# A change to a kernel

A Trainium2 kernel in raw Bass. Each change is traced through the code before it is run; then its result is given, and at the end why.

## The inputs

From the reference program:

~~~python
D_MODEL = 1024
BATCH = 1
SEQ = 512
DEPTH = 2
POOL_WIDTH = D_MODEL // 4
FOURIER_WIDTH = D_MODEL // 4
ATTN_WIDTH = D_MODEL // 2
POOL_WINDOWS = (2, 4, 8, 16)
N_POOL_GROUPS = len(POOL_WINDOWS)
POOL_GROUP_DIM = POOL_WIDTH // N_POOL_GROUPS
N_FOURIER_GROUPS = 4
FOURIER_GROUP_DIM = FOURIER_WIDTH // N_FOURIER_GROUPS
ATTN_HEADS = 4
ATTN_HEAD_DIM = ATTN_WIDTH // (2 * ATTN_HEADS)
ATTN_V_DIM = 2 * ATTN_HEAD_DIM
Q_BLOCK = 128
D_FF = 2816
IN_COLS = POOL_WIDTH + FOURIER_WIDTH + 3 * ATTN_WIDTH
NORM_EPS = 1e-6
HEAD_DIM = 64
N_HEADS_MOBA = 6
N_HEADS_DIL = 6
N_HEADS_MEM = 4
D_MOBA = N_HEADS_MOBA * HEAD_DIM
D_DIL = N_HEADS_DIL * HEAD_DIM
D_MEM = N_HEADS_MEM * HEAD_DIM
D_MIX = D_MOBA + D_DIL + D_MEM
D_IN = 4 * D_MOBA + 4 * D_DIL + 2 * D_MEM
N_MEM = 256
MOBA_BLOCK = 256
MOBA_TOPK = 3
MOBA_Q_CHUNK = 32
DIL_PATTERNS = ((128, 1), (512, 4), (2048, 16))
ROPE_THETA = 10000.0
EPS = 1e-6
_drawn_inputs = setup_inputs
def setup_inputs(seed=0):
    out = dict(first_inputs(seed))
    for name, value in second_inputs(seed + 1).items():
        if name != "x":
            out[name + "_2"] = value
    return out
def setup_inputs(seed=0):
    import zlib
    import numpy as np
    out = dict(_drawn_inputs(seed))
    spreads = {}
    factors = {'mem_2': 2.718, 'norm_g_2': 8.0, 'mem_norm_g_2': 8.0, 'qk_g_2': 8.0}
    for name, (base, spread) in spreads.items():
        noise = np.random.default_rng([zlib.crc32(name.encode()), seed]).standard_normal(out[name].shape)
        drawn = base * np.exp(spread * noise) if base else spread * noise
        out[name] = __import__('jax').numpy.asarray(drawn.astype(out[name].dtype))
    for name, factor in factors.items():
        out[name] = (out[name] * factor).astype(out[name].dtype)
    return out
~~~

## The kernel

This version passes the check below. Parts that the changes do not touch are left out, as marked.

~~~python
from contextlib import ExitStack
import math
import numpy as np
import concourse.bass as bass
from concourse import mybir
F32 = mybir.dt.float32
F32R = mybir.dt.float32r
ALU = mybir.AluOpType
ACT = mybir.ActivationFunctionType
AX_X = mybir.AxisListType.X
P = 128
D = 1024
T = 512
KB = D // P
TB = T // P
LAYERS = 2
FF = 2816
FB = FF // P
PANEL = 2048
LO_PARTS = 4
EPS = 1e-6
MASKED = -1e30
UP_PANELS = FB
DOWN_PANELS = FB // 2
FFN_PANELS = UP_PANELS + DOWN_PANELS
MIX_PANELS = 12
OUT_PANELS = 4
LAYER1_PANELS = 2 * FFN_PANELS + MIX_PANELS + OUT_PANELS
GROUPS = 8
LAYER2_PANELS = 2 * GROUPS + OUT_PANELS
BASE2 = LAYERS * LAYER1_PANELS
ALL_PANELS = BASE2 + LAYERS * LAYER2_PANELS
SPARE_PANELS = 2
DOWN_ORDER = [4, 5, 6, 7, 0, 1, 2, 3]
DONE_ORDER = [0, 1, 4, 6, 7, 5, 2, 3]
WARM = 6
X_PAIRS = [0, 4, 6, 2]
SUM_BANK = 4
MEAN_BLOCK = 3
HEADS1 = 4
UNITS1 = HEADS1 * TB
SLOPES = [2.0 ** (-8.0 * (i + 1) / HEADS1) for i in range(HEADS1)]
PAD = 8
WINDOWS = (2, 4, 8, 16)
TOE = 2 * T - P
G_FFN1, G_MIX, G_FFN2, G_POOL, G_HEAD, G_KEEP, G_LAM, NV1 = 0, 8, 16, 24, 26, 30, 31, 32
G_NORM, G_MEM, G_QK, NV2 = 0, 8, 16, 32
C_ID, C_MEAN, C_HALF, C_HEAD = range(4)
NC = 4 * P + 1
MIX_ORDER = (
# ... lines 51 to 61 left out
MIX_UNITS = [(kind, c, i % 4 if i < BEFORE1 else 2 + c, ends) for i, (kind, c, ends) in enumerate(MIX_ORDER)]
MEAN_STEPS = {UNITS1 - 4: 0, UNITS1 - 2: 1, UNITS1 + 1: 2, UNITS1 + 5: 3}
MEAN_BANKS = (2, 3, 2, 3)
FILL_STEPS = {5: 20, 7: 21, 8: 22, 9: 23, 10: 24, 11: 25}
NORM_STEPS = {UNITS1 + 1: 0, UNITS1 + 2: 1, UNITS1 + 4: 2, UNITS1 + 7: 3}
WHOLE = ("q", "k", "v")
NORMED = ("a", "f")
NU = len(MIX_UNITS)
NORMED_BEFORE = [sum(u[0] in NORMED for u in MIX_UNITS[:i]) for i in range(NU + 1)]
SPLIT_BEFORE = [sum(u[0] not in WHOLE for u in MIX_UNITS[:i]) for i in range(NU + 1)]
READY_BEFORE = [sum(u[3] is None for u in MIX_UNITS[:i]) for i in range(NU + 1)]
READY1 = READY_BEFORE[NU]
STEPS = 8
MEM_UNITS = 2 * TB
GROUP_PAIRS = GROUPS - 2
UNITS2 = MEM_UNITS + GROUP_PAIRS * TB
class Stage:
    def __init__(self, l, gi, branch):
        self.l, self.gi, self.branch = l, gi, branch
        self.memory = branch is None
        self.last = gi == GROUPS - 1
        if self.memory:
            self.every, self.widths = 1, [256] * MEM_UNITS
            self.u0, self.outs0 = UNITS2 * l, GROUPS * l
        else:
            self.every, self.widths = 2, [P * (b + 1) for b in range(TB)]
            self.u0 = UNITS2 * l + MEM_UNITS + TB * (gi - 2)
            self.outs0 = GROUPS * l + gi
LAG_ATT = 1
LAG_TR = 2
LAG_OUT = 3
LAG_Y = 4
Y_ORDER = [6, 7, 0, 1, 2, 3, 4, 5]
def lagged(here, before, s, lag):
    i = s - lag
    stage = here if i >= 0 else before
    i %= STEPS
    if stage is None or s - lag >= STEPS or i % stage.every:
        return None
    return stage, i // stage.every
def ends_group(u):
    return u % TB == TB - 1
def run_stages(l, step, producer, last=None, tail=None):
    before = None
    for gi in range(1, GROUPS):
        here = Stage(l, gi, None if gi == 1 else (gi - 2) // 3)
        produce = producer(l, gi) if gi + 1 < GROUPS else last
        for s in range(STEPS):
            step(here, before, s, produce)
        before = here
    for s in range(LAG_Y):
        step(None, before, s, tail)
# ... lines 114 to 151 left out
def build(nc, x, mem, stream, vecs, consts, dist, masks, recip, rope, out):
    ctx = ExitStack()
    with ctx:
        def sb(name, shape, dt=F32, stack=ctx):
            return stack.enter_context(nc.sbuf_tensor(name, shape, dt))
        def sem(name):
            return ctx.enter_context(nc.semaphore(name))
# ... lines 159 to 166 left out
        first.close()
        mix = ExitStack()
        q_sb = sb("q_sb", [P, HEADS1, T], F32, mix)
        k_sb = sb("k_sb", [P, HEADS1, T], F32, mix)
# ... lines 171 to 179 left out
        prob1 = sb("prob1", [P, 2, 2, T], F32, mix)
        pool = ExitStack()
        rec_sb = sb("rec_sb", [P, 2, T], F32, pool)
        apad = sb("apad", [P, 2, T + 2 * PAD], F32, pool)
        win = sb("win", [P, 2, T + 2 * PAD], F32, pool)
        pool.close()
        att1 = sb("att1", [P, 2, T], F32, mix)
        at_sb = sb("at_sb", [P, TB, T], F32, mix)
        mix.close()
        two = ExitStack()
        memn = sb("memn", [P, KB, 256], F32, two)
        vp = sb("vp", [P, TB, 2, P], F32, two)
# ... lines 192 to 196 left out
        att2 = sb("att2", [P, 2, T], F32, two)
        over = ExitStack()
        mh_hi = sb("mh_hi", [P, KB, 256], F32R, over)
        over.close()
        pt = sb("pt", [P, 2, TB, T], F32, two)
        mh_lo = sb("mh_lo", [P, KB, 256], F32R, two)
# ... lines 203 to 205 left out
        prob2 = sb("prob2", [P, 2, T], F32, two)
        two.close()
        sb("region", [P, 2 * FB * T])
        w_hi = sb("w_hi", [P, 2, PANEL], F32R)
        w_lo = sb("w_lo", [P, 2, PANEL], F32R)
        h_hi = sb("h_hi", [P, KB, T], F32R)
        h_lo = sb("h_lo", [P, KB, T], F32R)
        x_sb = sb("x_sb", [P, KB, T])
        raw = sb("raw", [P, 2, PANEL])
        cst = sb("cst", [P, NC])
        vec_sb = sb("vec_sb", [P, LAYERS * (NV1 + NV2) + KB + 8])
        v1_all = vec_sb[:, 0:LAYERS * NV1]
        v2_all = vec_sb[:, LAYERS * NV1:LAYERS * (NV1 + NV2)]
        fin_g = vec_sb[:, LAYERS * (NV1 + NV2):LAYERS * (NV1 + NV2) + KB]
        lam_sb = vec_sb[0:64, LAYERS * (NV1 + NV2) + KB:LAYERS * (NV1 + NV2) + KB + 8]
        fin_sq = sb("fin_sq", [P, KB])
        fin_g2 = sb("fin_g2", [P, KB])
        nlam_all = sb("nlam_all", [P, LAYERS])
        mem_rstd = sb("mem_rstd", [P, 256])
        scale2 = sb("scale2", [P, T])
        eps2 = sb("eps2", [P, T])
        sq = sb("sq", [P, 2, T])
        ms = sb("ms", [P, 2, T])
        guess = sb("guess", [P, 2, T])
        newt = sb("newt", [P, 2, T])
        hraw = sb("hraw", [P, 2, T])
        mx = sb("mx", [P, 2, 2])
        nmx = sb("nmx", [P, 2, 2])
        ssum = sb("ssum", [P, 2, 2])
        rsum = sb("rsum", [P, 2, 2])
        tok_rstd = sb("tok_rstd", [P, TB])
        tick = sb("tick", [P, 2])
        eps = cst[:, NC - 1:NC]
        def const(i):
            return cst[:, i * P:(i + 1) * P]
        ps = ctx.enter_context(nc.psum_tensor("ps", [P, 8, 512], F32))
        in_x = [sem(f"in_x{i}") for i in range(len(X_PAIRS))]
        in_cst = sem("in_cst")
        in_small = sem("in_small")
        in_mix = sem("in_mix")
        in_two = sem("in_two")
        raw_ready = [sem("raw_ready0"), sem("raw_ready1")]
        hi_split = sem("hi_split")
        lo_split = sem("lo_split")
        panel_done = sem("panel_done")
        x_ready = sem("x_ready")
        square_ready = sem("square_ready")
        square_sum = sem("square_sum")
        mean_ready = sem("mean_ready")
        guess_ready = sem("guess_ready")
        h_ready = sem("h_ready")
        h_hi_ready = sem("h_hi_ready")
# ... lines 258 to 287 left out
        s_oms = sem("s_oms")
        s_oraw = sem("s_oraw")
        s_oguess = sem("s_oguess")
        s_y = sem("s_y")
        h_free = sem("h_free")
        mem_sq = sem("mem_sq")
        mem_sum = sem("mem_sum")
        mem_guess = sem("mem_guess")
        mem_normed = sem("mem_normed")
        memh_ready = sem("memh_ready")
        chunk_ready = sem("chunk_ready")
        hn_in = sem("hn_in")
        hn_mm = sem("hn_mm")
        hn_ms = sem("hn_ms")
        hn_rot = sem("hn_rot")
        xs_ready = sem("xs_ready")
        turned = sem("turned")
        hn_guess = sem("hn_guess")
        hn_out = sem("hn_out")
        v_in = sem("v_in")
        v_tr = sem("v_tr")
        v_thi = sem("v_thi")
        g_in = sem("g_in")
        t_scores, t_max, t_exp, t_att, t_tr, t_thi = (
            sem(f"t_{n}") for n in ("scores", "max", "exp", "att", "tr", "thi"))
        t_rsum = sem("t_rsum")
        t_o = sem("t_o")
        t_y = sem("t_y")
        y_ready = sem("y_ready")
        stored = sem("stored")
        block = ctx.enter_context(nc.Block())
        units1 = [(h, b) for h in range(HEADS1) for b in range(TB)]
        @block.sync
        def _(sp):
            sp.dma_start(raw[:, 0, :], stream[0]).then_inc(raw_ready[0], 16)
            for i, m in enumerate(X_PAIRS):
                sp.dma_start(x_sb[:, m:m + 2, :], x.rearrange("p (k n) -> p k n", k=KB)[:, m:m + 2, :]).then_inc(in_x[i], 16)
# ... lines 325 to 331 left out
            def turn(l, gi, j):
                rot = 12 * l + 2 * (gi - 2) + j
                sp.wait_ge(xs_ready, rot + 1)
                if rot:
                    sp.wait_ge(hn_rot, rot)
                for i in range(4):
                    o, n = 32 * i, 32 * (i ^ 1)
                    sp.dma_start(hraw[o:o + 32, 1, :], xs[n:n + 32, j, :]).then_inc(turned, 16)
# ... lines 340 to 351 left out
        def _(gp):
            with gp.Fori(0, (ALL_PANELS + SPARE_PANELS) // 2) as i:
                for s in range(2):
                    for part in range(LO_PARTS):
                        if part % 2 == 0:
                            gp.wait_ge(hi_split, 4 * i + 2 * s + part // 2 + 1)
                        c = slice(PANEL // LO_PARTS * part, PANEL // LO_PARTS * (part + 1))
                        gp.tensor_tensor(w_lo[:, s, c], raw[:, s, c], w_hi[:, s, c].bitcast(F32),
                                         ALU.subtract).then_inc(lo_split, 1)
        @block.tensor
        def _(pe):
            def three(dst, l_hi, l_lo, r_hi, r_lo, first, last):
                pe.matmul(dst, l_hi, r_hi, start=first, stop=False)
                pe.matmul(dst, l_hi, r_lo, start=False, stop=False)
                return pe.matmul(dst, l_lo, r_hi, start=False, stop=last)
            def panel(p):
                pe.wait_ge(lo_split, LO_PARTS * (p + 1))
            def part(p, q):
                pe.wait_ge(lo_split, LO_PARTS * p + q + 1)
            def first_panel(n, p, s):
                part(p, 0)
                pe.wait_ge(x_ready, 8 * n + 2)
                w = [t[:, s, :].rearrange("p (k g n) -> p k g n", k=KB, g=2) for t in (w_hi, w_lo)]
                for i, k in enumerate(DONE_ORDER):
                    if i in (2, 3):
                        part(p, i)
                    pe.wait_ge(h_ready, 8 * n + i + 1)
                    for g in range(2):
                        mm = three(ps[:, g, :], w[0][:, k, g, :], w[1][:, k, g, :],
                                   h_hi[:, k, :], h_lo[:, k, :], i == 0, i == KB - 1)
                mm.then_inc(panel_done, 1)
            def square_mean(n):
                pe.wait_ge(square_sum, n + 1)
                pe.matmul(ps[:, SUM_BANK, :], const(C_MEAN), sq[:, 0, :], start=True, stop=True).then_inc(mean_ready, 1)
            def up(p, c, s, n=None):
                panel(p)
                w = [t[:, s, :].rearrange("p (k g n) -> p k g n", k=KB, g=2) for t in (w_hi, w_lo)]
                for k in range(KB):
                    if n is not None and k == MEAN_BLOCK:
                        if n == 0:
                            pe.wait_ge(in_cst, 16)
                        square_mean(n)
                    for g in range(2):
                        mm = three(ps[:, 2 * (c % 2) + g, :], w[0][:, k, g, :], w[1][:, k, g, :],
                                   h_hi[:, k, :], h_lo[:, k, :], k == 0, k == KB - 1)
                mm.then_inc(panel_done, 1)
            def down(p, d, s, F, first=False, last=False):
                panel(p)
                w = [t[:, s, :].rearrange("p (f n) -> p f n", f=2) for t in (w_hi, w_lo)]
# ... lines 401 to 410 left out
            def feed_forward(n, F, p0, odd):
                first_panel(n, p0, odd)
                up(p0 + 1, 1, 1 - odd, n)
                def two_up(i):
                    for c in range(2):
                        pe.wait_ge(gate_up_out, FB * F + 2 * i + c - 1)
                        up(p0 + 2 * i + c, c, (odd + c) % 2)
                if n == 0:
                    two_up(1)
                    pe.wait_ge(mem_sq, 2)
                    pe.matmul(ps[:, 5, 0:256], const(C_MEAN), mem_sqs[:, 0, 0:256],
                              start=True, stop=True).then_inc(mem_sum, 1)
                with pe.Fori(2 if n == 0 else 1, FB // 2) as i:
                    two_up(i)
# ... lines 425 to 427 left out
                for d in range(1, DOWN_PANELS):
                    pe.wait_ge(hid_ready, FB * F + (FB if d == DOWN_PANELS - 1 else FB - 2))
                    down(pd + d, d, (odd + d) % 2, F, last=(d == DOWN_PANELS - 1))
            def project_out(p0, odd, ready, order=range(KB), begun=(0, 0, 0, 0), frees=False):
                for j in range(OUT_PANELS):
                    for g in range(2):
# ... lines 434 to 446 left out
            def project(j, g, s, k, i):
                w = [t[:, s, :].rearrange("p (k g n) -> p k g n", k=KB, g=2) for t in (w_hi, w_lo)]
                return three(ps[:, DONE_ORDER[2 * j + g], :], w[0][:, i, g, :], w[1][:, i, g, :],
                             h_hi[:, k, :], h_lo[:, k, :], i == 0, i == KB - 1)
            def mixer1(l, n, p0):
                lo0 = NU * l
                def finish(i, mm):
                    mm.then_inc(unit_ready if MIX_UNITS[i][3] is None else panel_done, 1)
                def free_bank(i):
                    pe.wait_ge(unit_lo, lo0 + i - 3)
                def feature_major(i, j):
                    w = [t[:, (j + 1) % 2, :].rearrange("p (k g n) -> p k g n", k=KB, g=2) for t in (w_hi, w_lo)]
                    for g in range(2):
                        if i + g >= 4:
                            free_bank(i + g)
                        for k in range(KB):
                            if g == 0 and k % 2 == 0:
                                part(p0 + j, k // 2)
                            mm = three(ps[:, MIX_UNITS[i + g][2], :], w[0][:, k, g, :], w[1][:, k, g, :],
                                       h_hi[:, k, :], h_lo[:, k, :], k == 0, k == KB - 1)
                        finish(i + g, mm)
                    return i + 2
# ... lines 469 to 505 left out
                def yf(p, e, c, ts):
                    w = [t[:, e, :].rearrange("p (t n) -> p t n", t=TB) for t in (w_hi, w_lo)]
                    s = slice(256 * c + P * e, 256 * c + P * e + P)
                    for t in ts:
                        if c == 0:
                            part(p, t)
                        mm = three(ps[:, 2 + c, :], fc_hi[:, t, s], fc_lo[:, t, s],
                                   w[0][:, t, :], w[1][:, t, :], e == 0 and t == 0, e == 1 and t == TB - 1)
                    return mm
# ... lines 515 to 557 left out
                for s in range(UNITS1 + 6):
# ... lines 559 to 587 left out
                    if s in MEAN_STEPS:
# ... lines 589 to 594 left out
                        pe.matmul(ps[:, MEAN_BANKS[h], :], const(C_HEAD), sq[:, h % 2, :],
                                  start=True, stop=True).then_inc(s_osum, 1)
                    fill(s)
                project_out(p0 + MIX_PANELS, 1, lambda k: pe.wait_ge(s_y, HEADS1 * l + k - 3),
                            begun=(KB - 1, KB - 1, 0, 0), frees=True)
            def chunk_slices(s):
                return [t[:, s, :].rearrange("p (k g n) -> p k g n", k=KB, g=2) for t in (w_hi, w_lo)]
            def mem_chunk(c, p, act_hi, act_lo, width):
                w = chunk_slices(c // 2)
                for k in range(KB):
                    if c % 2 == 0 and k % 2 == 0:
                        part(p + c // 2, k // 2)
                    mm = three(ps[:, c, 0:width], w[0][:, k, c % 2, :], w[1][:, k, c % 2, :],
                               act_hi[:, k, :], act_lo[:, k, :], k == 0, k == KB - 1)
                mm.then_inc(panel_done if c % 2 else chunk_ready, 1)
            def head_mean(G, j, width):
                pe.wait_ge(hn_in, 2 * G + j + 1)
                pe.matmul(ps[:, 5 + 2 * j, 0:width], const(C_HALF), sq[:, j, 0:width],
                          start=True, stop=True).then_inc(hn_mm, 1)
            def scores(stage, u):
                b, w = u % TB, slice(0, stage.widths[u])
                c = slice(P * b, P * b + P)
                for h in range(2):
                    r = slice(64 * h, 64 * h + 64)
                    if stage.memory:
                        q, k = mq[r, u // TB, c], km[r, u // TB, w]
                    else:
                        q, k = qk[r, 0, c], qk[r, 1, w]
                    mm = pe.matmul(ps[:, h, w], q, k, start=True, stop=True)
                return mm
            def outputs(stage, u):
                kbs = 2 if stage.memory else TB
                for kb in range(kbs):
                    for h in range(2):
                        r = slice(64 * h, 64 * h + 64)
                        if stage.memory:
                            c, v = slice(0, T), vm[:, kb, u // TB, h, r]
                        else:
                            c, v = slice(P * kb, T), vp[:, kb, h, r]
                        mm = pe.matmul(ps[r, 5, c], v, pt[:, h, kb, c], start=kb == 0, stop=kb == kbs - 1)
                return mm
            def attention_step(here, before, s, produce):
# ... lines 637 to 656 left out
                if unit:
# ... lines 658 to 663 left out
                    for h in range(2):
                        for kb in range(stage.widths[u] // P):
# ... lines 666 to 668 left out
                            else:
                                dst, src = ps[:, 2 + h, P * kb:P * kb + P], att2[:, h, P * kb:P * kb + P]
                            mm = pe.transpose(dst, src, const(C_ID))
                    mm.then_inc(t_tr, 1)
                if produce:
                    produce(s)
                if here and not here.memory and s == 3:
                    pe.wait_ge(v_in, 7 * here.l + here.gi)
                    pe.wait_ge(t_y, GROUPS * here.l + here.gi)
                    for tb in range(TB):
                        mm = pe.transpose(ps[:, 5, P * tb:P * tb + P],
                                          hraw[:, 0, P * tb:P * tb + P], const(C_ID))
                    mm.then_inc(v_tr, 1)
            def pieces(p, c, bank, ks):
                w = chunk_slices(p % 2)
                for k in ks:
                    if c == 0 and k % 2 == 0:
                        part(p, k // 2)
                    mm = three(ps[:, bank, :], w[0][:, k, c, :], w[1][:, k, c, :],
                               h_hi[:, k, :], h_lo[:, k, :], k == 0, k == KB - 1)
                if KB - 1 in ks:
                    mm.then_inc(panel_done if c else chunk_ready, 1)
            def producer(l, gi):
                base = BASE2 + LAYER2_PANELS * l
                G = GROUPS * l + gi + 1
                p_gv = base + 2 * (gi + 1) + 1
                p_qk = base + 2 * (gi + 2)
                more = gi + 2 < GROUPS
                halves = [range(KB // 2), range(KB // 2, KB)]
                quarters = [range(KB // 4 * i, KB // 4 * (i + 1)) for i in range(4)]
                def mean(j):
                    pe.matmul(ps[:, 7, :], const(C_HALF), sq[:, j, :], start=True, stop=True).then_inc(hn_mm, 1)
                def step(s):
                    if gi == 1 and s == 0:
                        pieces(p_gv - 1, 1, 4, range(KB))
                    if s == 0 and not more:
                        pe.wait_ge(xs_ready, 12 * l + 2 * (gi - 1) + 1)
                    if s == 2:
                        pe.wait_ge(hn_in, 2 * G + 2)
                    if not more:
                        pieces(p_gv, s // 4, (6, 4)[s // 4], quarters[s % 4])
                    elif s < 4:
                        pieces(p_gv, s // 2, (7, 4)[s // 2], halves[s % 2])
                    else:
                        if s == 6:
                            pe.wait_ge(v_in, 7 * l + gi + 1)
                        pieces(p_qk, s // 2 - 2, (6, 4)[s // 2 - 2], halves[s % 2])
                    if s == 2:
                        if more:
                            pe.wait_ge(gate_raw, 7 * l + gi + 1)
                        mean(0)
                    if s == 3:
                        pe.wait_ge(hn_ms, 2 * G + 1)
                        mean(1)
                return step
            def stack2(l):
# ... lines 725 to 735 left out
                pe.wait_ge(square_sum, n + 1)
                mm = pe.matmul(ps[:, 6, :], const(C_MEAN), y[:, 0, :], start=True, stop=True)
                if l == 0:
                    mm = pe.matmul(ps[:, 4, :], const(C_MEAN), prob2[:, 1, :], start=True, stop=True)
                mm.then_inc(mean_ready, 1)
                mem_chunk(1, p0 + 2, h_hi, h_lo, T)
# ... lines 742 to 747 left out
                for c in range(2):
                    for tb in range(2):
                        mm = pe.transpose(ps[:, 4, 256 * tb + P * c:256 * tb + P * c + P],
                                          hraw[:, c, P * tb:P * tb + P], const(C_ID))
                mm.then_inc(v_tr, 1)
                mem_chunk(3, p0 + 2, h_hi, h_lo, T)
# ... lines 754 to 756 left out
                def tail(s):
                    if s > 3:
                        return
                    g = s // 2
                    if s == 0:
                        pe.wait_ge(t_max, UNITS2 * (l + 1))
                    for i in range(4) if s % 2 == 0 else range(4, KB - 1):
                        part(p0 + 2 * GROUPS, i // 2)
                        pe.wait_ge(y_ready, 8 * l + i + 1)
                        project(0, g, 0, Y_ORDER[i], i)
                def beside_last(s):
                    if s >= 2:
                        part(p0 + 2 * GROUPS + 1, s // 2 - 1)
                        pe.wait_ge(y_ready, 8 * l + s - 1)
                        for g in range(2):
                            project(1, g, 1, Y_ORDER[s - 2], s - 2)
# ... lines 773 to 779 left out
            pe.matmul(ps[:, 7, 0:4], newt[0:64, 0, 0:P], ms[0:64, 0, 0:4],
                      start=True, stop=True).then_inc(lam_mm, 1)
            for l in range(LAYERS):
                p0 = LAYER1_PANELS * l
# ... lines 784 to 790 left out
        def _(act):
            def split_half(s, half):
                c = slice(PANEL // 2 * half, PANEL // 2 * (half + 1))
                act.activation(w_hi[:, s, c], raw[:, s, c], ACT.Copy).then_inc(hi_split, 1)
            def split(p, s):
                act.wait_ge(raw_ready[s], 8 * (p - s) + 16)
                for half in range(2):
                    split_half(s, half)
            def split_after(p, s):
                act.wait_ge(panel_done, p + 1)
                split(p + 2, s)
            def guesses(src, width, done):
                w = slice(0, width)
                act.activation(guess[:, 0, w], src, ACT.Abs_reciprocal_sqrt, bias=eps)
                act.activation(ms[:, 0, w], src, ACT.Identity, bias=eps)
                act.drain()
                act.activation(newt[:, 0, w], guess[:, 0, w], ACT.Square).then_inc(done, 1)
            def pair_guesses(width):
                w = slice(0, width)
                act.activation(guess[:, :, w], ms[:, :, w], ACT.Abs_reciprocal_sqrt)
                act.drain()
                act.activation(newt[:, :, w], guess[:, :, w], ACT.Square).then_inc(hn_guess, 1)
            def gain1(l, at):
                return v1_all[:, NV1 * l + at:NV1 * l + at + KB]
            def gained(n, gain, last_panel=None, odd=0, h_used=False, begin=False, first_up=None):
                def square(i):
                    slot = (sq[:, 0, :], sq[:, 1, :], hraw[:, 0, :], hraw[:, 1, :],
                            ps[:, 4, :], ps[:, 6, :], ps[:, 7, :], ps[:, 5, :])[i]
                    act.activation(slot, x_sb[:, DONE_ORDER[i], :], ACT.Square).then_inc(square_ready, 1)
                def high(i):
                    m = DONE_ORDER[i]
                    act.activation(h_hi[:, m, :], x_sb[:, m, :], ACT.Copy,
                                   scale=gain[:, m:m + 1]).then_inc(h_hi_ready, 1)
# ... lines 824 to 854 left out
            def gained2(n, gain, last_panel, h_used):
                def square(i):
                    act.activation(y[:, i, :], x_sb[:, DONE_ORDER[i], :], ACT.Square).then_inc(square_ready, 1)
                def high(i):
                    m = DONE_ORDER[i]
                    act.activation(h_hi[:, m, :], x_sb[:, m, :], ACT.Copy,
                                   scale=gain[:, m:m + 1]).then_inc(h_hi_ready, 1)
# ... lines 862 to 870 left out
                for i in range(KB - 2, KB):
                    square(i)
            def feed_forward(F, p0, odd, before_two=False):
                def two_silu(i, begun=0):
                    for e in range(2):
                        if e >= begun:
                            split_after(p0 + 2 * i + e, (odd + e) % 2)
                        act.wait_ge(gate_in, FB * F + 2 * i + e + 1)
                        act.activation(hraw[:, e, :], hraw[:, e, :], ACT.Silu).then_inc(silu_ready, 1)
                two_silu(0, 1)
                if F == 0:
                    act.wait_ge(in_two, 16)
                    act.activation(mem_sqs[:], mem_sb[:], ACT.Square).then_inc(mem_sq, 1)
                    two_silu(1)
                    two_silu(2)
# ... lines 886 to 888 left out
                    act.drain()
                    act.activation(newt[:, 1, 0:256], guess[:, 1, 0:256], ACT.Square).then_inc(mem_guess, 1)
                with act.Fori(3 if F == 0 else 1, FB // 2) as i:
                    two_silu(i)
# ... lines 893 to 899 left out
            def mixer1(l, p0):
# ... lines 901 to 930 left out
                def head_bias(h):
                    if h >= 2:
                        act.wait_ge(s_max, 2 * (UNITS1 * l + TB * (h - 1)))
                    act.activation(bias[:, h % 2, :], dist_sb[:], ACT.Copy, scale=SLOPES[h]).then_inc(bias_ready, 1)
                def head_mean(h):
                    act.wait_ge(s_osum, HEADS1 * l + h + 1)
                    if h >= 2:
                        act.wait_ge(s_y, HEADS1 * l + h - 1)
                    act.activation(ms[:, h % 2, :], ps[:, MEAN_BANKS[h], :], ACT.Identity, bias=eps).then_inc(s_oms, 1)
                def head_guess(h):
                    act.drain()
                    act.activation(guess[:, h % 2, :], ms[:, h % 2, :], ACT.Abs_reciprocal_sqrt)
                    act.drain()
                    act.activation(newt[:, h % 2, :], guess[:, h % 2, :], ACT.Square).then_inc(s_oguess, 1)
                u0 = UNITS1 * l
                act.wait_ge(in_mix, 32 * l + 32)
                head_bias(0)
                act.wait_ge(unit_lo, NU * l + BEFORE1)
                for s in range(UNITS1 + 7):
                    if s - 1 in FILL_STEPS:
                        unit_high(FILL_STEPS[s - 1])
                    if s >= 6 and (s - 6) % TB == TB - 1 and s - 6 < UNITS1:
                        h = (s - 6) // TB
                        act.wait_ge(s_o, 2 * (HEADS1 * l + h + 1))
                        if h >= 2:
                            act.wait_ge(s_osum, HEADS1 * l + h - 1)
                        act.activation(sq[:, h % 2, :], ps[:, 6 + h % 2, :], ACT.Square).then_inc(s_osq, 1)
                    if s - 1 in MEAN_STEPS:
                        h = MEAN_STEPS[s - 1]
# ... lines 960 to 988 left out
                        if ends is not None:
                            split_after(p0 + ends, (ends + 1) % 2)
                    if s == 4:
                        split_after(p0 + 9, 0)
                for j in range(OUT_PANELS - 1):
                    split_after(p0 + MIX_PANELS + j, (j + 1) % 2)
            def head_norm_in(j, bank, width, gain):
                w = slice(0, width)
                g = v2_all[:, bass.ds(gain, 1)]
                act.activation(xs[:, j, w], ps[:, bank, w], ACT.Copy, scale=g)
                act.activation(sq[:, j, w], ps[:, bank, w], ACT.Square).then_inc(hn_in, 1)
            def mean_square(i, j, bank, width):
                w = slice(0, width)
                act.wait_ge(hn_mm, i + 1)
                act.activation(ms[:, j, w], ps[:, bank, w], ACT.Identity, bias=eps).then_inc(hn_ms, 1)
            def query_out(l, gi):
                G = GROUPS * l + gi
                act.wait_ge(chunk_ready, 2 * G + 1)
                act.activation(sq[:, 0, :], ps[:, 6, :], ACT.Square).then_inc(hn_in, 1)
                act.wait_ge(hn_out, G)
                act.activation(xs[:, 0, :], ps[:, 6, :], ACT.Copy,
                               scale=v2_all[:, bass.ds(NV2 * l + G_QK + 2 * gi, 1)]).then_inc(xs_ready, 1)
            def key_out(l, gi):
                p = BASE2 + LAYER2_PANELS * l + 2 * gi
                act.wait_ge(panel_done, p + 1)
                act.activation(xs[:, 1, :], ps[:, 4, :], ACT.Copy,
                               scale=v2_all[:, bass.ds(NV2 * l + G_QK + 2 * gi + 1, 1)]).then_inc(xs_ready, 1)
                act.activation(sq[:, 1, :], ps[:, 4, :], ACT.Square).then_inc(hn_in, 1)
                split(p + 2, 0)
            def second_split(l, gi):
                p = BASE2 + LAYER2_PANELS * l + 2 * gi + 1
                act.wait_ge(panel_done, p + 1)
                split(p + 2, 1)
            def attention_step(here, before, s, produce):
                if here and here.memory and s == 3:
                    act.wait_ge(gate_raw, 7 * here.l + 1)
                    act.activation(y[:, 6:8, :], y[:, 6:8, :], ACT.Silu).then_inc(g_in, 1)
                unit = lagged(here, before, s, LAG_TR)
                if unit:
                    stage, u = unit
                    b, kbs = u % TB, stage.widths[u] // P
                    act.wait_ge(t_tr, stage.u0 + u + 1)
                    if b == 0 and (u or not stage.memory):
                        act.wait_ge(t_o, stage.outs0 + u // TB)
                    if stage.memory:
                        src = ps[:, 2 + u % 2, :].rearrange("p (h k n) -> p h k n", h=2, k=2)
# ... lines 1035 to 1082 left out
            def producer(l, gi):
                return None
            def stack2(l):
# ... lines 1086 to 1112 left out
                act.drain()
                act.activation(y[:, 2:4 - l, :], att2[:, n, :], ACT.Square).then_inc(scale_guess, 1)
                act.wait_ge(panel_done, p0 + 3)
                head_norm_in(1, 1, T, qk + 3)
# ... lines 1117 to 1131 left out
            def load_memory():
                act.dma_start(memn[:].rearrange("p k n -> p (k n)"), mem).then_inc(in_two, 16)
# ... lines 1134 to 1152 left out
        def _(dve):
            rstd = guess[:, 0, :]
            def newton(width, slots=1, first=0):
                at = (slice(None), slice(first, first + slots), slice(0, width))
                dve.scalar_tensor_tensor(out=newt[at], in0=ms[at], scalar=0.5, in1=newt[at], op0=ALU.mult, op1=ALU.mult)
                dve.drain()
                dve.scalar_tensor_tensor(out=guess[at], in0=newt[at], scalar=1.5, in1=guess[at],
                                         op0=ALU.subtract, op1=ALU.mult, reverse0=True)
                dve.drain()
            def remainder(dst, src, hi):
                return dve.tensor_tensor(dst, src, hi.bitcast(F32), ALU.subtract)
            def low(n, i, gain):
                m = DONE_ORDER[i]
                dve.wait_ge(h_hi_ready, 8 * n + i + 1)
                dve.scalar_tensor_tensor(out=h_lo[:, m, :], in0=x_sb[:, m, :], scalar=gain[:, m:m + 1],
                                         in1=h_hi[:, m, :].bitcast(F32), op0=ALU.mult,
                                         op1=ALU.subtract).then_inc(h_ready, 1)
            def add_squares(n):
                dve.wait_ge(square_ready, 8 * n + KB)
                dve.tensor_tensor(sq[:], ps[:, 4:6, :], sq[:], ALU.add)
                dve.tensor_tensor(ps[:, 6:8, :], ps[:, 6:8, :], hraw[:], ALU.add)
                dve.drain()
                dve.tensor_tensor(sq[:, 0, :], ps[:, 6, :], sq[:, 0, :], ALU.add)
                dve.tensor_tensor(ps[:, 7, :], ps[:, 7, :], sq[:, 1, :], ALU.add)
                dve.drain()
                dve.tensor_tensor(sq[:, 0, :], ps[:, 7, :], sq[:, 0, :], ALU.add).then_inc(square_sum, 1)
            def add_squares2(n, weighted):
                def add(out, i, acc, w):
                    if w is None:
                        return dve.tensor_tensor(out, y[:, i, :], acc, ALU.add)
                    return dve.scalar_tensor_tensor(out=out, in0=y[:, i, :], scalar=w, in1=acc,
                                                    op0=ALU.mult, op1=ALU.add)
                for i, m in enumerate(DONE_ORDER):
                    dve.wait_ge(square_ready, 8 * n + i + 1)
                    if i == 0:
                        if weighted:
                            dve.tensor_scalar(ps[:, 4, :], y[:, 0, :], fin_sq[:, m:m + 1], None, ALU.mult)
                        dve.tensor_copy(ps[:, 6, :], y[:, 0, :])
                    else:
                        last = i == KB - 1
                        if weighted:
                            add(prob2[:, 1, :] if last else ps[:, 4, :], i, ps[:, 4, :], fin_sq[:, m:m + 1])
                        ins = add(y[:, 0, :] if last else ps[:, 6, :], i, ps[:, 6, :], None)
                    dve.drain()
                ins.then_inc(square_sum, 1)
            def update(done, scale, n=None, gain=None, lag=1):
                for i in range(KB + lag):
                    if i < KB:
                        m = DONE_ORDER[i]
                        dve.wait_ge(*done(i))
                        dve.scalar_tensor_tensor(out=x_sb[:, m, :], in0=ps[:, m, :], scalar=scale, in1=x_sb[:, m, :],
                                                 op0=ALU.mult, op1=ALU.add).then_inc(x_ready, 1)
                    if n is not None and 0 <= i - lag < KB:
                        low(n, i - lag, gain)
                if n is not None and n < 3 * LAYERS:
                    add_squares(n)
            def feed_forward(n, F, p0, o0, next_n, next_gain):
                dve.wait_ge(guess_ready, n + 1)
                newton(T)
                def two_gated(i):
                    for e in range(2):
                        dve.wait_ge(panel_done, p0 + 2 * i + e + 1)
                        c = bass.ds(2 * i + e, 1)
                        dve.tensor_tensor(hraw[:, e, :], ps[:, 2 * e, :], rstd, ALU.mult).then_inc(gate_in, 1)
                        dve.tensor_tensor(sq[:, e, :], ps[:, 2 * e + 1, :], rstd, ALU.mult).then_inc(gate_up_out, 1)
                        dve.drain()
                        dve.wait_ge(silu_ready, FB * F + 2 * i + e + 1)
# ... lines 1220 to 1222 left out
                        dve.drain()
                        remainder(hid_lo[:, c, :], sq[:, e:e + 1, :], hid_hi[:, c, :]).then_inc(hid_ready, 1)
                if n == 0:
                    two_gated(0)
# ... lines 1227 to 1254 left out
            def project_out(p0, o0, next_n=None, next_gain=None, lag=KB):
                update(lambda i: (panel_done, p0 + i // 2 + 1) if i % 2 else (out_ready, o0 + i // 2 + 1),
                       1.0, next_n, next_gain, lag)
            def pool_block(l, c):
# ... lines 1259 to 1282 left out
                dve.drain()
                remainder(m_lo[:, c, :], hraw[:, c, :], m_hi[:, c, :]).then_inc(pooled, 1)
            def mixer1(l, n, p0):
                dve.wait_ge(guess_ready, n + 1)
# ... lines 1287 to 1291 left out
                def unit_done(i):
                    kind, c, bank, ends = MIX_UNITS[i]
                    if ends is None:
                        dve.wait_ge(unit_ready, READY1 * l + READY_BEFORE[i + 1])
                    else:
                        dve.wait_ge(panel_done, p0 + ends + 1)
                def unit_whole(i):
                    kind, c, bank, ends = MIX_UNITS[i]
                    src = ps[:, bank, :]
                    unit_done(i)
                    if kind == "v":
                        ins = dve.tensor_scalar(v_sb[:, c, :], src, tok_rstd[:, c:c + 1], None, ALU.mult)
                    else:
                        ins = dve.scalar_tensor_tensor(out=(q_sb if kind == "q" else k_sb)[:, c, :], in0=src,
                                                       scalar=-0.125 if kind == "q" else 1.0,
                                                       in1=rstd, op0=ALU.mult, op1=ALU.mult)
                    ins.then_inc(unit_lo, 1)
# ... lines 1309 to 1344 left out
                for s in range(UNITS1 + 8):
# ... lines 1346 to 1376 left out
                    if s in NORM_STEPS:
# ... lines 1378 to 1385 left out
                        dve.drain()
                        remainder(h_lo[:, 4 + h, :], hraw[:, 0, :], h_hi[:, 4 + h, :]).then_inc(s_y, 1)
                project_out(p0 + MIX_PANELS, 18 * l + KB - 1, n + 1, v1_all[:, NV1 * l + G_FFN2:NV1 * l + G_FFN2 + KB], KB - 2)
            def head_root(G, width):
                dve.wait_ge(hn_guess, G + 1)
                newton(width, 2)
            def head_norm(width, scales, dst):
                w = slice(0, width)
                for j in range(2):
                    ins = dve.scalar_tensor_tensor(out=dst[:, j, w], in0=xs[:, j, w], scalar=scales[j],
                                                   in1=guess[:, j, w], op0=ALU.mult, op1=ALU.mult)
                ins.then_inc(hn_out, 1)
            def attention_step(here, before, s, produce):
# ... lines 1399 to 1420 left out
                if here and s == 4 and not here.last:
                    G = GROUPS * here.l + here.gi + 1
# ... lines 1423 to 1448 left out
                    k = TB * (here.gi - 2) + s // 2
                    dve.scalar_tensor_tensor(out=x_sb[:, k, :], in0=x_sb[:, k, :], scalar=fin_g[:, k:k + 1],
                                             in1=y[:, 5, :], op0=ALU.mult, op1=ALU.mult)
                if produce:
                    produce(s)
            def head_ms(i, j, bank):
                dve.wait_ge(hn_mm, i + 1)
                dve.tensor_tensor(ms[:, j, :], ps[:, bank, :], eps2[:], ALU.add).then_inc(hn_ms, 1)
            def producer(l, gi):
                G = GROUPS * l + gi + 1
                p_gv = BASE2 + LAYER2_PANELS * l + 2 * (gi + 1) + 1
                more = gi + 2 < GROUPS
                def rotate(j):
                    dve.wait_ge(turned, 64 * (12 * l + 2 * (gi - 1) + j + 1))
                    dve.tensor_tensor(xs[:, j, :], xs[:, j, :], rope_sb[:, 0, :], ALU.mult)
                    dve.tensor_tensor(hraw[:, 1, :], hraw[:, 1, :], rope_sb[:, 1, :], ALU.mult)
                    dve.drain()
                    dve.tensor_tensor(xs[:, j, :], xs[:, j, :], hraw[:, 1, :], ALU.add).then_inc(hn_rot, 1)
                def step(s):
                    if s == 1:
                        rotate(0)
                    if s == (2 if more else 4):
                        dve.wait_ge(chunk_ready, 2 * G + 2)
                        dve.tensor_tensor(y[:, gi - 1, :], ps[:, 7 if more else 6, :], scale2[:], ALU.mult).then_inc(gate_raw, 1)
                    if s == 3:
                        head_ms(2 * G, 0, 7)
                        rotate(1)
                    if s == (4 if more else STEPS - 1):
                        dve.wait_ge(panel_done, p_gv + 1)
                        dve.tensor_tensor(hraw[:, 0, :], ps[:, 4, :], scale2[:], ALU.mult).then_inc(v_in, 1)
                    if s == 5:
                        head_root(G, T)
                return step
            def memory_norm(l):
                for k in range(KB):
                    g = v2_all[:, bass.ds(NV2 * l + G_MEM + k, 1)]
                    dve.tensor_scalar(mh_hi[:, k, :], memn[:, k, :], g, None, ALU.mult)
                    dve.drain()
                    dve.scalar_tensor_tensor(out=mh_lo[:, k, :], in0=memn[:, k, :], scalar=g,
                                             in1=mh_hi[:, k, :].bitcast(F32), op0=ALU.mult,
                                             op1=ALU.subtract).then_inc(memh_ready, 1)
            def stack2(l):
                n = 3 * LAYERS + l
                p0 = BASE2 + LAYER2_PANELS * l
                g0 = GROUPS * l
                add_squares2(n, l == 0)
                head_root(g0, 256)
                head_norm(256, (1.0, 1.0), km)
                dve.wait_ge(mean_ready, n + 1)
                if l == 0:
                    dve.tensor_scalar(prob2[:, 1, :], ps[:, 6, :], EPS, None, ALU.add)
                    dve.drain()
                    dve.scalar_tensor_tensor(out=prob2[:, 0, :], in0=prob2[:, 1, :], scalar=EPS, in1=ps[:, 4, :],
                                             op0=ALU.mult, op1=ALU.add).then_inc(scale_in, 1)
                else:
                    dve.tensor_scalar(prob2[:, 0, :], ps[:, 6, :], EPS, None, ALU.add).then_inc(scale_in, 1)
                dve.drain()
                dve.tensor_scalar(eps2[:], prob2[:, 0, :], EPS, None, ALU.mult)
                dve.drain()
                head_ms(2 * g0 + 2, 0, 5)
                dve.wait_ge(scale_guess, l + 1)
                a, b = slice(0, 2 - l), slice(2, 4 - l)
                dve.scalar_tensor_tensor(out=y[:, b, :], in0=prob2[:, a, :], scalar=0.5, in1=y[:, b, :],
                                         op0=ALU.mult, op1=ALU.mult)
                dve.drain()
                dve.scalar_tensor_tensor(out=scale2[:], in0=y[:, 2, :], scalar=1.5, in1=att2[:, 0, :],
                                         op0=ALU.subtract, op1=ALU.mult, reverse0=True)
                if l == 0:
                    dve.scalar_tensor_tensor(out=y[:, 5, :], in0=y[:, 3, :], scalar=1.5, in1=att2[:, 1, :],
                                             op0=ALU.subtract, op1=ALU.mult, reverse0=True)
                dve.drain()
                head_ms(2 * g0 + 3, 1, 7)
                head_root(g0 + 1, T)
                head_norm(T, (0.125, 0.125), mq)
                def split_y(i):
                    k = Y_ORDER[i]
                    dve.drain()
                    if i == 0:
                        dve.wait_ge(panel_done, p0 + 2 * GROUPS)
                    dve.tensor_copy(h_hi[:, k, :], y[:, k, :])
                    dve.drain()
                    remainder(h_lo[:, k, :], y[:, k, :], h_hi[:, k, :]).then_inc(y_ready, 1)
                def beside_last(s):
                    if s >= 1:
                        split_y(s - 1)
# ... lines 1534 to 1577 left out
def blocks(w, cols):
    r, n = w.shape
    return w.reshape(r // P, P, n // cols, cols).transpose(2, 1, 0, 3).reshape(n // cols, P, -1)
def weight_stream(inp, const):
    out = np.zeros((ALL_PANELS + SPARE_PANELS, P, PANEL), np.float32)
    at = 0
    def put(panels):
        nonlocal at
        out[at:at + len(panels), :, :panels.shape[2]] = panels
        at += len(panels)
    def feed_forward(gate, up, down):
        both = np.stack([gate.reshape(D, FB, P), up.reshape(D, FB, P)], 2).reshape(D, 2 * FF)
        put(blocks(both, 2 * P))
        put(down.reshape(DOWN_PANELS, 2, P, D).transpose(0, 2, 1, 3).reshape(DOWN_PANELS, P, PANEL))
    def out_blocks(w):
        put(blocks(w.reshape(D, KB, P)[:, DONE_ORDER].reshape(D, D), 2 * P))
# ... lines 1594 to 1620 left out
def columns(v):
    return v.reshape(-1, P).T
def kernel(**inputs):
# ... lines 1624 to 1626 left out
    const = shape_constants()
# ... lines 1628 to 1648 left out
    args = [nc.dram_tensor(f"in_{k}", a.shape, mybir.dt.from_np(a.dtype), kind="ExternalInput").ap()
            for k, a in arrays.items()]
    args.append(nc.dram_tensor("out_x", (P, KB, T), F32, kind="ExternalOutput").ap())
# ... lines 1652 to 1657 left out
~~~

## The check

Each version is built for the chip and then run in the instruction-level simulator with its race detector on. The run must end, and the outputs must be finite and agree with the reference within bounds. A version can fail by a data race, a semaphore race, a deadlock, NaN or inf, wrong values, a read of memory that it has not written, or a refusal by the build. The simulator fills memory that was never written with NaN and refuses most reads of bytes that still belong to an earlier tile.

## Change 1, to the kernel above

~~~diff
--- before.py
+++ after.py
@@ -224,9 +224,15 @@
         mem_rstd = sb("mem_rstd", [P, 256])
         scale2 = sb("scale2", [P, T])
         eps2 = sb("eps2", [P, T])
+        turns = ExitStack()
+        sq_lo = sb("sq_lo", [P, 2, T], F32R, turns)
+        turns.close()
         sq = sb("sq", [P, 2, T])
         ms = sb("ms", [P, 2, T])
         guess = sb("guess", [P, 2, T])
+        turns = ExitStack()
+        sq_hi = sb("sq_hi", [P, 2, T], F32R, turns)
+        turns.close()
         newt = sb("newt", [P, 2, T])
         hraw = sb("hraw", [P, 2, T])
         mx = sb("mx", [P, 2, 2])
@@ -236,6 +242,7 @@
         tok_rstd = sb("tok_rstd", [P, TB])
         tick = sb("tick", [P, 2])
         eps = cst[:, NC - 1:NC]
+        half_r = sb("half_r", [P, P], F32R)
         def const(i):
             return cst[:, i * P:(i + 1) * P]
         ps = ctx.enter_context(nc.psum_tensor("ps", [P, 8, 512], F32))
@@ -303,6 +310,7 @@
         xs_ready = sem("xs_ready")
         turned = sem("turned")
         hn_guess = sem("hn_guess")
+        hn_lo = sem("hn_lo")
         hn_out = sem("hn_out")
         v_in = sem("v_in")
         v_tr = sem("v_tr")
@@ -697,7 +705,9 @@
                 halves = [range(KB // 2), range(KB // 2, KB)]
                 quarters = [range(KB // 4 * i, KB // 4 * (i + 1)) for i in range(4)]
                 def mean(j):
-                    pe.matmul(ps[:, 7, :], const(C_HALF), sq[:, j, :], start=True, stop=True).then_inc(hn_mm, 1)
+                    pe.wait_ge(hn_lo, 12 * l + 2 * (gi - 1) + j + 1)
+                    pe.matmul(ps[:, 7, :], half_r[:], sq_hi[:, j, :], start=True, stop=False)
+                    pe.matmul(ps[:, 7, :], half_r[:], sq_lo[:, j, :], start=False, stop=True).then_inc(hn_mm, 1)
                 def step(s):
                     if gi == 1 and s == 0:
                         pieces(p_gv - 1, 1, 4, range(KB))
@@ -1004,16 +1014,18 @@
             def query_out(l, gi):
                 G = GROUPS * l + gi
                 act.wait_ge(chunk_ready, 2 * G + 1)
-                act.activation(sq[:, 0, :], ps[:, 6, :], ACT.Square).then_inc(hn_in, 1)
+                act.activation(sq[:, 0, :], ps[:, 6, :], ACT.Square)
                 act.wait_ge(hn_out, G)
                 act.activation(xs[:, 0, :], ps[:, 6, :], ACT.Copy,
                                scale=v2_all[:, bass.ds(NV2 * l + G_QK + 2 * gi, 1)]).then_inc(xs_ready, 1)
+                act.activation(sq_hi[:, 0, :], ps[:, 6, :], ACT.Square).then_inc(hn_in, 1)
             def key_out(l, gi):
                 p = BASE2 + LAYER2_PANELS * l + 2 * gi
                 act.wait_ge(panel_done, p + 1)
                 act.activation(xs[:, 1, :], ps[:, 4, :], ACT.Copy,
                                scale=v2_all[:, bass.ds(NV2 * l + G_QK + 2 * gi + 1, 1)]).then_inc(xs_ready, 1)
-                act.activation(sq[:, 1, :], ps[:, 4, :], ACT.Square).then_inc(hn_in, 1)
+                act.activation(sq[:, 1, :], ps[:, 4, :], ACT.Square)
+                act.activation(sq_hi[:, 1, :], ps[:, 4, :], ACT.Square).then_inc(hn_in, 1)
                 split(p + 2, 0)
             def second_split(l, gi):
                 p = BASE2 + LAYER2_PANELS * l + 2 * gi + 1
@@ -1464,12 +1476,19 @@
                     dve.tensor_tensor(hraw[:, 1, :], hraw[:, 1, :], rope_sb[:, 1, :], ALU.mult)
                     dve.drain()
                     dve.tensor_tensor(xs[:, j, :], xs[:, j, :], hraw[:, 1, :], ALU.add).then_inc(hn_rot, 1)
+                def square_low(j):
+                    dve.wait_ge(hn_in, 2 * G + j + 1)
+                    remainder(sq_lo[:, j, :], sq[:, j, :], sq_hi[:, j, :]).then_inc(hn_lo, 1)
                 def step(s):
+                    if s == 0:
+                        square_low(0)
                     if s == 1:
                         rotate(0)
                     if s == (2 if more else 4):
                         dve.wait_ge(chunk_ready, 2 * G + 2)
                         dve.tensor_tensor(y[:, gi - 1, :], ps[:, 7 if more else 6, :], scale2[:], ALU.mult).then_inc(gate_raw, 1)
+                    if s == 2:
+                        square_low(1)
                     if s == 3:
                         head_ms(2 * G, 0, 7)
                         rotate(1)
@@ -1491,6 +1510,8 @@
                 n = 3 * LAYERS + l
                 p0 = BASE2 + LAYER2_PANELS * l
                 g0 = GROUPS * l
+                if l == 0:
+                    dve.tensor_copy(half_r[:], const(C_HALF))
                 add_squares2(n, l == 0)
                 head_root(g0, 256)
                 head_norm(256, (1.0, 1.0), km)
~~~

### Trace

1. The diff, hunk by hunk:
   - Allocation: `sq_lo` [128,2,512] F32R opened and closed just before `sq`; `sq_hi` likewise just before `newt`; a new `half_r` [128,128] F32R.
   - Semaphore `hn_lo`.
   - PE `mean(j)`: waits `hn_lo`, then two matmuls into bank 7 in place of one.
   - ACT `query_out`: the square into `sq[:,0]` loses its increment; a second square of bank 6 into `sq_hi[:,0]` is placed after the `xs_ready` copy and carries `hn_in`.
   - ACT `key_out`: a second square of bank 4 into `sq_hi[:,1]`, carrying `hn_in`.
   - DVE producer: `square_low(0)` at s=0 and `square_low(1)` at s=2.
   - DVE `stack2`: `half_r` is filled at l=0.

2. Space and aliasing. `turns.close()` frees the address before the next `sb`, so `sq_lo` lies on `sq` and `sq_hi` on `newt`, each 4096 bytes per partition. Growth is 512 bytes, for `half_r`. The printed buffers are: region 90112; w, h, x and raw 98304; cst 2052; vec 576; fin pair 64; nlam 8; mem_rstd 1024; scale2 and eps2 4096; five 4096-byte buffers 20480; small ones 88. That is 216804, or 217316 after the change. The passing kernel already exceeds the 212992 that remains after the descriptor scratch, so that scratch is not deducted in full here; against the 229376 active bytes, 12060 remain. Space is not the failure.

3. Is `half_r` legal and written in time? `dve.tensor_copy(half_r[:], const(C_HALF))` rounds F32 to F32R in SBUF. `cst` has landed: PE waits `in_cst` before the first `square_mean`, and DVE later waits on results derived from it. PE reads `half_r` only after `hn_lo`, which DVE raises much later, past many drains. Layer 1 reuses the same copy. The matmul operands are F32R on both sides. Closed.

4. Does `remainder(sq_lo, sq, sq_hi)` damage itself? It writes each element at the address it reads, one to one, with `sq_hi` elsewhere. The Trainium skill gives `tensor_tensor` no two-port mode, so no half of the tensor runs ahead. The `sq` read is ordered: the ACT square precedes the square carrying `hn_in`, and ACT is strict FIFO. Both halves hold finite values.

5. Counts. For l=0, gi=1, G=2: DVE waits `hn_in` 5 and 6, and PE waits `hn_lo` 1 and 2. For gi=3, `hn_lo` is 5 and 6; for gi=6 it is 11 and 12. For l=1, gi=1 it is 13 and 14. Six producer stages with two increments each give 12 per layer, so `12 * l + 2 * (gi - 1) + j + 1` fits. `hn_in` still gets one increment per half.

6. Can `sq_hi` overwrite a live `newt`? The newton of group G-1 reads `newt`; `head_norm` then follows it and raises `hn_out` to G. `query_out` does `act.wait_ge(hn_out, G)` before its `sq_hi` write, so slot 0 is safe. `key_out` follows on the same ACT queue as far as the buffers imply; its call site is in the left-out part of attention_step. In the other direction, `pair_guesses` writes `newt` after reading `ms`, whose second half comes from a `head_ms` that waits for the second `hn_mm`, after both means. Its own call line is left out, but its data need that order.

7. Can `sq` be rewritten while PE reads `sq_lo`? For a following group, `query_out` waits `chunk_ready`, raised at s=5 by PE, after `mean(1)` at s=3. Matmuls complete in program order, so that increment covers both reads, and through `hn_lo` the DVE write too.

8. Bank 7 with two matmuls: the first has start=True and the second start=False onto the same 512 columns, one group in the bank, with `hn_mm` on the last. `mean(1)` waits `hn_ms` 2G+1 at s=3, and `mean(0)` in the `more` case waits `gate_raw`. Closed.

9. Does the earlier DVE wait at s=0 deadlock? It needs `query_out` of group gi+1, which needs `hn_out` G from DVE. The existing `rotate(0)` at s=1 already needed the same `hn_out` through `xs_ready` and `turned`. The call sites in attention_step are left out, so whether ACT needs DVE work of s=1 first cannot be read. In the last producer PE itself needs `xs_ready` at s=0, which points to an early `query_out`. No cycle is shown.

10. The new late reads of PSUM: which PE wait protects each bank?
   - Bank 4, key: PE rewrites it for the gate/value panel at s=2 when `more`, or at s=4 otherwise. Before that `pe.wait_ge(hn_in, 2 * G + 2)` runs at s=2, and the last bank-4 read in `key_out` carries that increment. Closed.
   - Bank 6, query, `more` true: the next writer is `pieces(p_qk, ...)` at s=4, after the same s=2 wait. Closed.
   - Bank 6, query, `more` false: gi=6, l=0, G=7. At s=0 PE does `pe.wait_ge(xs_ready, 12 * l + 2 * (gi - 1) + 1)`, value 11, and then `pieces(p_gv, 0, 6, quarters[0])`, whose first matmul starts a write of `ps[:, 6, :]`.

11. Follow the last case. `xs_ready` counts two per group: groups 2 to 6 give 10, and the 11th is the copy in `query_out(0, 7)`. Formerly that copy was the last ACT read of bank 6: the square stood before it in a FIFO queue. Now the order is square, copy with `.then_inc(xs_ready, 1)`, then `act.activation(sq_hi[:, 0, :], ps[:, 6, :], ACT.Square)`. The increment fires when the copy completes, with the last square still to run over 512 columns. PE is released by 11 and may write bank 6 while ACT reads it.

12. Does another line hold PE? `part(p, 0)` waits on `lo_split` of panel base+15. Its high half comes from `second_split(l, 6)`, which needs only panel base+13, finished at s=3 of the preceding stage, so it can be ready before this `query_out`. `hn_in` is waited on by PE only at s=2, two steps later; `hn_lo` likewise. `square_low(0)` on DVE at s=0 waits for the new square, but PE waits on nothing from it at s=0. Waits inside attention_step are partly left out; the explicit `xs_ready` wait for this very bank suggests that they do not cover it. The Trainium skill's page on PSUM says a TensorE write and a ScalarE read in one bank and quadrant collide in hardware without arbitration, with wrong reads.

13. Weighing. The counts, aliases and operands close. The fault is bank 6 in the seventh group: the new square reads it after the semaphore that frees it for PE. Nothing printed orders the two, so the forecast is that the race detector reports a PSUM conflict between the `p_gv` matmul of the last producer and the `sq_hi[:, 0, :]` square. A deadlock from the earlier DVE wait is only a lesser possibility.

Verdict before the run: it fails with a data race (chance of passing: 12 in 100).

### Result

The version failed with a data race.

~~~text
PsumBankConflict: PSUM bank conflict (core 0): PE WRITE(ps) and the earlier Activation READ(ps) both use PSUM bank 6, partitions 0-31, and nothing orders them: the earlier instruction is Activation instruction #937 and engine PE is only synchronized with Activation instructions through #936.
Prior Instruction I-10259 : ACT Activation out=[dt.float32r@sq_hi_set:[[1024, 128], [1, 512]]] in=[dt.float32@ps_set+3072:[[4096, 128], [1, 512]], 0, 1, 0] func=ActivationFunctionType.Square  update:S[hn_in]++1
Current Instruction I-6744 :  PE Matmult wait:S[lo_split]>=717 out=[dt.float32@ps_set+3072:[[4096, 128], [1, 512]]] in=[dt.float32r@h_hi_set:[[4096, 128], [1, 512]], dt.float32r@w_hi_set+2048:[[4096, 128], [1, 128]]] start_tensor_calc=True stop_tensor_calc=False tile_size=(128, 128) tile_position=(0, 0) 
~~~

## Trying a fix

Steps 11 and 12 found it. Activation #937 is the `sq_hi[:, 0, :]` square; #936, the last one PE has seen, is likely the `xs_ready` copy. The square must precede that copy but follow `hn_out`. `key_out` needs no such move: bank 4 is freed by `hn_in`.

~~~diff
--- before.py
+++ after.py
@@ -1017,7 +1017,7 @@
                 act.activation(sq[:, 0, :], ps[:, 6, :], ACT.Square)
                 act.wait_ge(hn_out, G)
+                act.activation(sq_hi[:, 0, :], ps[:, 6, :], ACT.Square).then_inc(hn_in, 1)
                 act.activation(xs[:, 0, :], ps[:, 6, :], ACT.Copy,
                                scale=v2_all[:, bass.ds(NV2 * l + G_QK + 2 * gi, 1)]).then_inc(xs_ready, 1)
-                act.activation(sq_hi[:, 0, :], ps[:, 6, :], ACT.Square).then_inc(hn_in, 1)
             def key_out(l, gi):
                 p = BASE2 + LAYER2_PANELS * l + 2 * gi
~~~

The copy is again the last bank 6 read, so `xs_ready` 11 covers both squares. `hn_out` still precedes the write over `newt`, and no count or address changes. The failing run had reached the last producer, so the earlier stages with `square_low(0)` likely did not deadlock. What remains is a fault later than that producer, in layer 1 where `sq` and `newt` are reused, or a value out of bounds; both look unlikely. Chance of passing: 87 in 100.

The patched version passed the check.

The pass confirms that the simulator finds no unordered access to bank 6 once the square precedes the `xs_ready` copy; the patched version was not run on a chip. It cures the fault and keeps both squares. It gives up the earlier copy: in every group `query_out`'s `xs_ready` now follows the second square, though only the last producer frees the bank by it. The try's "must precede that copy" is too strict: with the copy left first, PE could instead wait on `hn_in` for `2 * G + 1` at s=0 of the last producer, before it writes bank 6.

## Why change 1 failed

By the error message and the Trainium skill's page on PSUM, a TensorE write and a ScalarE read of one bank and quadrant must be ordered. Before the change the copy that raises `xs_ready` was the last bank 6 read in ACT's FIFO queue, so its increment covered both reads. On a chip an overlap would go wrong: the hardware does not arbitrate, and reports `PSUM_COLLISION` with wrong reads.

The trace in hindsight. Steps 10 to 12 decided it; the wait value 11 and panel base+15 recount correctly.

Step 12's "waited on by PE only at s=2" is too wide: `head_mean` also waits on `hn_in`; within the producer's `step` the statement holds for `hn_in`. Its "`hn_lo` likewise" is too narrow: `mean(1)` waits on `hn_lo` at s=3 as well, which does not touch the verdict. Its "needs only panel base+13" leaves out the wait on `raw_ready[1]` in `split`, which does not touch the verdict either. Step 13's "seventh group" is group index 7, the eighth of 8.

Steps 6, 9 and 12 rested partly on left-out lines of attention_step. The patched version keeps the aliases, the counts and the early `square_low(0)` wait, and passes, so for the simulator the doubts about `newt` and `sq` reuse and the possible deadlock of step 9 are settled.

To carry over. When a change adds a PSUM read behind an instruction whose increment frees that bank, check every wait on that semaphore, including branches such as `not more` that reuse the bank earlier, and either move the read ahead of that instruction or have the next engine that uses the bank wait for the new last read.
